# A change to a kernel

A Trainium2 kernel in Tile. Each change is traced through the code before it is run; then its result is given, and at the end why.

## The inputs

From the reference program:

~~~python
D_MODEL = 1024
BATCH = 1
SEQ = 512
DEPTH = 2
DA_HEADS = 4
DA_QK_DIM = 64
DA_V_DIM = 2 * DA_QK_DIM
DA_ROT_DIM = DA_QK_DIM // 4
ROPE_THETA = 500000.0
Q_BLOCK = 128
RET_HEADS = 4
RET_QK_DIM = 32
RET_V_DIM = 2 * RET_QK_DIM
RET_THETA = 10000.0
RET_CHUNK = 128
POOL_GROUPS = 4
POOL_DIM = 64
POOL_WINDOWS = (2, 4, 8, 16)
DA_WIDTH = DA_HEADS * DA_V_DIM
RET_WIDTH = RET_HEADS * RET_V_DIM
POOL_WIDTH = POOL_GROUPS * POOL_DIM
MIX_WIDTH = DA_WIDTH + RET_WIDTH + POOL_WIDTH
SPLIT_SIZES = (DA_HEADS * 2 * DA_QK_DIM, DA_HEADS * 2 * DA_QK_DIM, DA_WIDTH,
               RET_HEADS * RET_QK_DIM, RET_HEADS * RET_QK_DIM, RET_WIDTH, RET_WIDTH,
               POOL_WIDTH)
IN_WIDTH = 2560
D_FF = 2816
CONV_WIDTH = 3
EPS = 1e-6
kernel_name = "hymba_style_diffattn_retention_pool_hybrid"
_drawn_inputs = setup_inputs
def setup_inputs(seed: int = 0) -> dict:
    key = jax.random.key(seed)
    ks = jax.random.split(key, 24)
    f32 = jnp.float32
    def nrm(k, shape, scale):
        return jax.random.normal(k, shape, f32) * scale
    def gain(k, shape):
        return 1.0 + 0.05 * jax.random.normal(k, shape, f32)
    L = DEPTH
    return {
        "x": nrm(ks[0], (BATCH, SEQ, D_MODEL), 1.0),
        "norm_mix_pre": gain(ks[1], (L, D_MODEL)),
        "norm_mix_post": gain(ks[2], (L, D_MODEL)),
        "w_in": nrm(ks[3], (L, D_MODEL, IN_WIDTH), D_MODEL ** -0.5),
        "lambda_q1": nrm(ks[4], (L, DA_QK_DIM), 0.1),
        "lambda_k1": nrm(ks[5], (L, DA_QK_DIM), 0.1),
        "lambda_q2": nrm(ks[6], (L, DA_QK_DIM), 0.1),
        "lambda_k2": nrm(ks[7], (L, DA_QK_DIM), 0.1),
        "diff_subln": gain(ks[8], (L, DA_V_DIM)),
        "ret_norm": gain(ks[9], (L, RET_WIDTH)),
        "pool_w": nrm(ks[10], (L, POOL_GROUPS, POOL_DIM, POOL_DIM), POOL_DIM ** -0.5),
        "pool_scale": 0.5 + 0.1 * jax.random.normal(ks[11], (L, POOL_WIDTH), f32),
        "w_out": nrm(ks[12], (L, MIX_WIDTH, D_MODEL), MIX_WIDTH ** -0.5),
        "norm_mlp_pre": gain(ks[13], (L, D_MODEL)),
        "norm_mlp_post": gain(ks[14], (L, D_MODEL)),
        "w_up": nrm(ks[15], (L, D_MODEL, 2 * D_FF), D_MODEL ** -0.5),
        "conv_w": nrm(ks[16], (L, CONV_WIDTH, 2 * D_FF), CONV_WIDTH ** -0.5),
        "conv_b": nrm(ks[17], (L, 2 * D_FF), 0.02),
        "w_down": nrm(ks[18], (L, D_FF, D_MODEL), D_FF ** -0.5),
    }
def setup_inputs(seed=0):
    import zlib
    import numpy as np
    out = dict(_drawn_inputs(seed))
    spreads = {}
    factors = {}
    for name, (base, spread) in spreads.items():
        noise = np.random.default_rng([zlib.crc32(name.encode()), seed]).standard_normal(out[name].shape)
        drawn = base * np.exp(spread * noise) if base else spread * noise
        out[name] = __import__('jax').numpy.asarray(drawn.astype(out[name].dtype))
    for name, factor in factors.items():
        out[name] = (out[name] * factor).astype(out[name].dtype)
    return out
~~~

## The kernel

This version passes the check below. Parts that the changes do not touch are left out, as marked.

~~~python
# ... lines 1 to 6 stand in the diff
from concourse import mybir
from concourse._compat import with_exitstack
F32 = mybir.dt.float32
F32R = mybir.dt.float32r
I32 = mybir.dt.int32
AF = mybir.ActivationFunctionType
# ... lines 13 to 18 stand in the diff
DEPTH = 2
NT = S // P
KC = D // P
# ... lines 22 to 28 left out
NW = 6
NRAW = 3
_CONST_PARTS = [
    ("ident", 128), ("mask", 128), ("decay", 512), ("xi", 128), ("zeta", 4), ("bm", 4),
# ... lines 33 to 40 left out
_PAR_PARTS = [("conv", 44 * 4), ("gmix", 8), ("gmlp", 8), ("subln", 1), ("retn", 2), ("pools", 2), ("pw", 256)]
_PAR_AT = {}
# ... lines 43 to 47 left out
def _constants():
# ... lines 49 to 65 left out
    pos = np.arange(S, dtype=np.float32)
    for name, rot, theta in (("a", 16, 500000.0), ("r", 32, 10000.0)):
# ... lines 68 to 70 left out
        for f, fn in (("cos", np.cos), ("sin", np.sin)):
            t = fn(ang).reshape(NT, P, half).transpose(1, 0, 2)
# ... lines 73 to 80 left out
def tile_trunk(ctx: ExitStack, tc: tile.TileContext, x, win, wout, wup, wdown, gpost, par, lam, const, out):
    nc = tc.nc
    te, ve, se, ge, sy = nc.tensor, nc.vector, nc.scalar, nc.gpsimd, nc.sync
    one = ctx.enter_context(tc.tile_pool(name="one", bufs=1))
    wp = ctx.enter_context(tc.tile_pool(name="wp", bufs=NW))
    rp = ctx.enter_context(tc.tile_pool(name="rp", bufs=NRAW))
    t4p = ctx.enter_context(tc.tile_pool(name="t4p", bufs=2))
# ... lines 88 to 94 stand in the diff
        return f"{s}_{uid[0]}"
    TAGS = {"m": ["m"] * 4, "x": ["s", "s", "b", "o"]}
    BUFS = {"m": 4, "s": 2, "b": 1, "o": 1}
    def bank(tag, shape=(P, 512)):
        return pp.tile(list(shape), F32, tag=tag, name=nm("ps_" + tag), bufs=BUFS[tag])
    ROLES = {"any": list(range(8)), "p0": [0, 1, 2], "p1": [3, 4], "aT": [5, 6], "on": [7]}
    turn = {r: 0 for r in ROLES}
    def t2(role="any", w=512):
        ring = ROLES[role]
        k = ring[turn[role] % len(ring)]
        turn[role] += 1
        return t2p.tile([P, w], F32, tag=f"t2_{k}", name=nm("t2"), padded_shape=[P, 512])
    def t4():
        return t4p.tile([P, D], F32, tag="t4", name=nm("t4"))
    def small(w):
        return sp.tile([P, w], F32, tag="sm", name=nm("sm"), padded_shape=[P, 16])
    def rot_tmp(w):
        return sp.tile([P, w], F32, tag="rt", name=nm("rt"), bufs=2, padded_shape=[P, 256])
    cst = one.tile([P, NCONST], F32, tag="cst", name="cst")
    def C(name):
        lo, hi = _CONST_AT[name]
        return cst[:, lo:hi]
    ident = C("ident")
    xs = one.tile([P, NT, D], F32, tag="xs", name="xs")
    hth = one.tile([P, KC, S], F32R, tag="hth", name="hth")
    htl = one.tile([P, KC, S], F32R, tag="htl", name="htl")
    units = []
    for l in range(DEPTH):
# ... lines 123 to 134 left out
    state = {"dma": 0, "split": 0, "free": NW, "space": None}
    params = {}
    def load_params(l):
        t = one.tile([P, NPAR], F32, tag="par", name=nm("par"))
        se.dma_start(t, par[l])
        pr = {k: t[:, lo:hi] for k, (lo, hi) in _PAR_AT.items()}
# ... lines 141 to 149 left out
        ve.tensor_tensor(out=lp.rearrange("p (a d) -> p a d", a=2), in0=lv[:, :, 0, :], in1=lv[:, :, 1, :], op=ALU.mult)
# ... lines 151 to 155 left out
        ve.tensor_tensor(out=nl, in0=le[:, 1:2], in1=le[:, 0:1], op=ALU.subtract)
# ... lines 157 to 164 left out
        r = rp.tile([P, D], F32, tag="raw", name=nm("raw"))
        sy.dma_start(r, units[j][0])
        raws[j] = r
    def emit_split():
        j = state["split"]
# ... lines 170 to 172 left out
        if kind == "out" and i >= KC - 3:
            if state["space"] is None:
                return False
            n = 2 * (i - KC + 3)
            h, lo = state["space"][:, n, :], state["space"][:, n + 1, :]
        else:
            if state["free"] == 0:
                return False
            state["free"] -= 1
            h = wp.tile([P, D], F32R, tag="wh", name=nm("wh"))
            lo = wp.tile([P, D], F32R, tag="wl", name=nm("wl"))
        state["split"] += 1
        r = raws.pop(j)
        if kind == "down":
            se.copy(h, r)
            ve.tensor_tensor(out=lo, in0=r, in1=h.bitcast(F32), op=ALU.subtract)
        else:
            pr = params[l]
            if kind == "out":
                cuts = [(0, D, pr["ws"][:, i:i + 1])]
            else:
                g = pr["gmix" if kind == "in" else "gmlp"]
                cuts = [(c * 512, c * 512 + 512, g[:, 2 * i + c:2 * i + c + 1]) for c in range(2)]
            for a, b, sc in cuts:
                se.activation(h[:, a:b], r[:, a:b], AF.Copy, scale=sc)
# ... lines 198 to 249 stand in the diff
        del halves[j]
        kind, l, i = units[j][1]
        if kind != "out" or i < KC - 3:
            pending.append(2)
    def tick():
        for i in range(len(pending)):
            pending[i] -= 1
        while pending and pending[0] <= 0:
# ... lines 258 to 272 stand in the diff
        ve.tensor_scalar(v, ss, inv_n, EPS, op0=ALU.mult, op1=ALU.add)
        ve.tensor_scalar(hv, ss, 0.5 * inv_n, 0.5 * EPS, op0=ALU.mult, op1=ALU.add)
        ve.tensor_scalar(y.bitcast(I32), v.bitcast(I32), -0.5, RSQRT_MAGIC, op0=ALU.mult, op1=ALU.add)
        for _ in range(3):
            if n == 1:
                ve.tensor_scalar(t, y, y, hv, op0=ALU.mult, op1=ALU.mult)
                ve.tensor_scalar(y, t, 1.5, y, op0=ALU.subtract, op1=ALU.mult)
            else:
                ve.tensor_tensor(out=t, in0=y, in1=y, op=ALU.mult)
                ve.tensor_tensor(out=t, in0=t, in1=hv, op=ALU.mult)
                ve.scalar_tensor_tensor(y, t, 1.5, y, op0=ALU.subtract, op1=ALU.mult)
        return y
    def norm_token(t):
        ss = small(1)
        h = t4()
        se.activation(h, xs[:, t, :], AF.Square, accum_out=ss)
        r = rsqrt(ss, 1, 1.0 / D)
        se.activation(h, xs[:, t, :], AF.Copy, scale=r)
        return h
    def transpose_token(t, h, tags):
        for half in range(2):
            b = bank(tags[half])
            for c in range(4):
                kc = half * 4 + c
                te.transpose(b[:, c * P:(c + 1) * P], h[:, kc * P:(kc + 1) * P], ident)
            bv = b.rearrange("p (c q) -> p c q", c=4)
            dh = hth[:, half * 4:half * 4 + 4, t * P:(t + 1) * P]
            se.copy(dh, bv)
            ve.tensor_tensor(out=htl[:, half * 4:half * 4 + 4, t * P:(t + 1) * P], in0=bv, in1=dh.bitcast(F32), op=ALU.subtract)
    def finish_token(t, ys, gp):
        ss = small(2)
        yg = [t2(), t2()]
        for h in range(2):
            scr = t2()
            se.activation(scr, ys[h], AF.Square, accum_out=ss[:, h:h + 1])
        for h in range(2):
            ve.tensor_tensor(out=yg[h], in0=ys[h], in1=gp[:, h * 512:(h + 1) * 512], op=ALU.mult)
        s1 = small(1)
        ve.tensor_tensor(out=s1, in0=ss[:, 0:1], in1=ss[:, 1:2], op=ALU.add)
        r = rsqrt(s1, 1, 1.0 / D)
        for h in range(2):
            xh = xs[:, t, h * 512:(h + 1) * 512]
            ve.scalar_tensor_tensor(xh, yg[h], r, xh, op0=ALU.mult, op1=ALU.add)
    def load_gain(row):
        g = one.tile([P, D], F32, tag="gain", name=nm("gain"))
        se.dma_start(g, gpost[row:row + 1, :].to_broadcast([P, D]))
        return g
    def mm3(ps, lh, ll, rh, rl, start, stop):
        te.matmul(ps, lhsT=lh, rhs=rh, start=start, stop=False)
        te.matmul(ps, lhsT=lh, rhs=rl, start=False, stop=False)
        te.matmul(ps, lhsT=ll, rhs=rh, start=False, stop=stop)
    def item_tok(ps, j, t, u):
        wh, wl = halves[u]
        for c in range(2):
            kc = 2 * j + c
            sl = slice(t * P, (t + 1) * P)
            mm3(ps, hth[:, kc, sl], htl[:, kc, sl], wh[:, c * 512:(c + 1) * 512], wl[:, c * 512:(c + 1) * 512],
                start=(kc == 0), stop=(kc == KC - 1))
    def item_feat(ps, j, ft, u, a=0, b=S):
        wh, wl = halves[u]
        for c in range(2):
            kc = 2 * j + c
            sl = slice(c * 512 + ft * P, c * 512 + (ft + 1) * P)
            mm3(ps[:, a:b], wh[:, sl], wl[:, sl], hth[:, kc, a:b], htl[:, kc, a:b], start=(kc == 0), stop=(kc == KC - 1))
    CHUNKS = {0: (1, range(0, 4)), 1: (2, range(4, 6)), 2: (3, range(6, 7)), 3: (4, range(7, 8))}
    def chunk_tiles(which):
        res = {}
        for w in which:
            tg, ks = CHUNKS[w]
            th = one.tile([P, len(ks), S], F32R, tag=f"ch{tg}", name=nm("ch"))
            tl = one.tile([P, len(ks), S], F32R, tag=f"cl{tg}", name=nm("cl"))
            for c, k in enumerate(ks):
                res[k] = (th, tl, c)
# ... lines 346 to 363 stand in the diff
    emit_dma()
    se.dma_start(cst[:, P:], const[:, P:])
    load_params(0)
    emit_dma()
# ... lines 368 to 383 stand in the diff
    q_order = (0, 1, 2, 3)
    for l in range(DEPTH):
        pr = params[l]
        u0 = unit[0]
        U = one.tile([P, 12 * 512], F32, tag="U", name=nm("U"))
        qT = U[:, 0:2048].rearrange("p (h s) -> p h s", h=4)
        kT = U[:, 2048:4096].rearrange("p (h s) -> p h s", h=4)
        vv = U[:, 4096:6144].rearrange("p (t f) -> p t f", t=4)
        vr = one.tile([P, NT, 256], F32, tag="U4", name=nm("vr"))
        sg = one.tile([P, 2, S], F32, tag="gain", name=nm("sg"))
        rtok = [one.tile([P, 2, 256], F32, tag=f"ch{3 + f}", name=nm("rtok")) for f in range(2)]
        pooled = [one.tile([P, S], F32, tag=f"cl{3 + f}", name=nm("pooled")) for f in range(2)]
        mixc = chunk_tiles([0, 1])
        def rope(src, groups, width, half, cos, sin):
            v = src.rearrange("p (g d) -> p g d", d=width)
            rot = v[:, :, 0:2 * half].rearrange("p g (s e) -> p g s e", s=2)
            n = groups * 2 * half
            shp = [P, groups, 2, half]
            ct, st = rot_tmp(n), rot_tmp(n)
            cv = ct.rearrange("p (g s e) -> p g s e", g=groups, s=2)
            sv = st.rearrange("p (g s e) -> p g s e", g=groups, s=2)
            cb = cos.unsqueeze(1).unsqueeze(1).to_broadcast(shp)
            sb = sin.unsqueeze(1).unsqueeze(1).to_broadcast(shp)
            ve.tensor_tensor(out=cv, in0=rot, in1=cb, op=ALU.mult)
            ve.tensor_tensor(out=sv, in0=rot, in1=sb, op=ALU.mult)
            ve.tensor_tensor(out=v[:, :, 0:half], in0=cv[:, :, 0, :], in1=sv[:, :, 1, :], op=ALU.subtract)
            ve.tensor_tensor(out=v[:, :, half:2 * half], in0=cv[:, :, 1, :], in1=sv[:, :, 0, :], op=ALU.add)
        cosa = C("cosa").rearrange("p (t e) -> p t e", t=NT)
# ... lines 412 to 459 stand in the diff
                          rhs=kT[64 * m:64 * m + 64, h, 0:n], start=True, stop=True)
                ve.tensor_tensor(out=sb[:, n - P:n], in0=sb[:, n - P:n], in1=C("mask"), op=ALU.add)
                ve.tensor_reduce(nm2[:, m:m + 1], sb[:, 0:n], axis=AX.X, op=ALU.max, negate=True)
# ... lines 463 to 470 stand in the diff
            ve.tensor_tensor(out=c2, in0=rc[:, 1:2], in1=pr["nlam"], op=ALU.mult)
# ... lines 472 to 478 stand in the diff
            b = bank("b")
            for k in range(i + 1):
                te.transpose(b[:, k * P:(k + 1) * P], a[:, k * P:(k + 1) * P], ident)
# ... lines 482 to 489 stand in the diff
                o_of[i] = bank("o")
            o = o_of[i]
# ... lines 492 to 498 stand in the diff
                ss = small(4)
                ve.tensor_reduce(ss, sq.rearrange("p (h d) -> p h d", h=4), axis=AX.X, op=ALU.add)
                r = rsqrt(ss, 4, 1.0 / P)
                on = t2("on")
# ... lines 503 to 511 stand in the diff
            dh = th[:, 0:n, i * P:(i + 1) * P]
            se.copy(dh, bv)
            ve.tensor_tensor(out=tl[:, 0:n, i * P:(i + 1) * P], in0=bv, in1=dh.bitcast(F32), op=ALU.subtract)
        def unit_e(i):
# ... lines 516 to 527 stand in the diff
        def ret_1(c):
            tok = rtok[c // 2][:, c % 2, :]
            b = bank("b")
            te.transpose(b[:, 0:P], tok[:, 0:P], ident)
            te.transpose(b[:, P:2 * P], tok[:, P:2 * P], ident)
            w = t4()
            qe, kq, kz = w[:, 0:512], w[:, 512:768], w[:, 768:896]
            ge.memset(qe, 0.0)
            zeta = C("zeta").unsqueeze(2).to_broadcast([P, 4, 32])
            ve.tensor_tensor(out=kz.rearrange("p (h d) -> p h d", h=4), in0=tok[:, 128:256].rearrange("p (h d) -> p h d", h=4), in1=zeta, op=ALU.mult)
            for h in range(4):
                sl = slice(32 * h, 32 * h + 32)
                se.copy(qe[sl, h * P:(h + 1) * P], b[sl, 0:P])
# ... lines 541 to 558 stand in the diff
            if c > 0:
                te.matmul(b[:, 0:256], lhsT=kq[:, P:2 * P], rhs=st_bd[0], start=True, stop=False, skip_group_check=True)
# ... lines 561 to 578 stand in the diff
            ve.tensor_reduce(mu, ob, axis=AX.X, op=ALU.add)
            ve.tensor_scalar(mu, mu, 1.0 / 64, None, op0=ALU.mult)
# ... lines 581 to 588 stand in the diff
            ve.tensor_reduce(ss, sq.rearrange("p (h d) -> p h d", h=4), axis=AX.X, op=ALU.add)
# ... lines 590 to 612 stand in the diff
            def window(dst, src, lag, sl=slice(0, P)):
                ve.tensor_copy(dst[sl, 0:lag], src[sl, 0:lag])
                ve.tensor_tensor(out=dst[sl, lag:S], in0=src[sl, lag:S], in1=src[sl, 0:S - lag], op=ALU.add)
            window(a, u, 1)
            if f == 1:
                window(b2, a, 2)
                window(a, b2, 4)
            window(b2, a, 8 if f else 2, slice(64, 128))
            fx = C("fix").rearrange("p (f e) -> p f e", f=2)
# ... lines 622 to 669 stand in the diff
                banks[s, t] = bank("m")
            u = u0 + 4 * s + j
            (item_feat if s == 4 else item_tok)(banks[s, t], j, t, u)
            if rel:
# ... lines 674 to 688 stand in the diff
                if t not in ys:
# ... lines 690 to 699 stand in the diff
                if hook is not None:
# ... lines 701 to 735 stand in the diff
        conv = pr["conv"].rearrange("p (f c) -> p f c", c=4)
        U2 = one.tile([P, 12, S], F32, tag="U", name=nm("U2"))
        U3 = one.tile([P, 2, S], F32, tag="U4", name=nm("U3"))
        def act32(k):
            return U2[:, k - KC, :] if k < KC + 12 else U3[:, k - KC - 12, :]
        slots = chunk_tiles(range(4))
        gates = {}
        def conv_f(ps, f):
            acc = t2()
            se.activation(acc, ps, AF.Identity, bias=conv[:, f, 3:4], scale=conv[:, f, 2:3])
            ve.scalar_tensor_tensor(acc[:, 1:S], ps[:, 0:S - 1], conv[:, f, 1:2], acc[:, 1:S], op0=ALU.mult, op1=ALU.add)
            ve.scalar_tensor_tensor(acc[:, 2:S], ps[:, 0:S - 2], conv[:, f, 0:1], acc[:, 2:S], op0=ALU.mult, op1=ALU.add)
            return acc
        def up_done(ps, g, ft):
            if ft < 2:
# ... lines 751 to 757 stand in the diff
                gt = gates.pop(k)
                if k < KC:
                    ve.tensor_tensor(out=acc, in0=acc, in1=gt, op=ALU.mult)
                    ah, al, c = slots[k]
                    se.copy(ah[:, c, :], acc)
# ... lines 763 to 769 stand in the diff
            bks = {}
            def up_item(j, ft, a, b, rel, done_):
                if ft not in bks:
                    bks[ft] = bank(tags[ft])
                item_feat(bks[ft], j, ft, u0 + 4 * g + j, a, b)
                if rel:
                    release(u0 + 4 * g + j)
                if done_:
                    up_done(bks[ft], g, ft)
# ... lines 779 to 786 stand in the diff
        split_at = set()
        def prep_act(k):
            if k in slots or k >= NFF:
                return
            dst = (hth, htl, k - KC) if k < 2 * KC else slots[k - 2 * KC]
# ... lines 792 to 798 stand in the diff
                split_at.add(k)
                prep_act(KC + 2 * (k - 2))
                prep_act(KC + 2 * (k - 2) + 1)
# ... lines 802 to 804 left out
        q_order = (2, 3, 0, 1)
        plan = [(k, t) for pair in ((0, 1), (2, 3)) for k in range(2) for t in pair]
# ... lines 807 to 813 stand in the diff
    import concourse.bacc as _bacc
    import concourse.tile as _tile
    from concourse import mybir as _mybir
    from concourse.bass_utils import run_bass_kernel_spmd as _run
    a = {k: _np.asarray(v) for k, v in inputs.items()}
    L = DEPTH
# ... lines 820 to 822 left out
    pw = _np.zeros((L, P, 256), _np.float32)
    for g in range(4):
        r, f = g % 2, g // 2
        pw[:, 64 * r:64 * r + 64, 128 * f + 64 * r:128 * f + 64 * r + 64] = a["pool_w"][:, g]
    lam = _np.concatenate([a["lambda_q1"], a["lambda_k1"], a["lambda_q2"], a["lambda_k2"]], axis=-1)
    par = _np.concatenate([
        conv, cols(a["norm_mix_pre"]), cols(a["norm_mlp_pre"]), a["diff_subln"][:, :, None],
        cols(a["ret_norm"]), cols(a["pool_scale"]), pw], axis=-1)
    win = a["w_in"].reshape(L, 4, 2, P, 5, 512).transpose(0, 4, 1, 3, 2, 5).reshape(L, 5, 4, P, D)
    wup = a["w_up"].reshape(L, 4, 2, P, 2, NG, 256).transpose(0, 5, 1, 3, 2, 4, 6).reshape(L, NG, 4, P, D)
    gpost = _np.stack([a["norm_mix_post"], a["norm_mlp_post"]], axis=1).reshape(2 * L, D)
    feed = {
        "x": a["x"].reshape(S, D), "win": win, "wout": a["w_out"].reshape(L, KC, P, D), "wup": wup,
        "wdown": a["w_down"].reshape(L, NFF, P, D), "gpost": gpost, "par": par, "lam": lam, "cst": _constants(),
# ... lines 837 to 839 left out
    for name, v in feed.items():
        v = _np.ascontiguousarray(v)
        arrays[f"in_{name}"] = v
        args.append(nc.dram_tensor(f"in_{name}", v.shape, _mybir.dt.from_np(v.dtype), kind="ExternalInput").ap())
    args.append(nc.dram_tensor("out_0", (S, D), _mybir.dt.float32, kind="ExternalOutput").ap())
# ... lines 845 to 848 left out
~~~

## The check

Each version is built for the chip and then run in the instruction-level simulator with its race detector on. The run must end, and the outputs must be finite and agree with the reference within bounds. A version can fail by a data race, a semaphore race, a deadlock, NaN or inf, wrong values, a read of memory that it has not written, or a refusal by the build. The simulator fills memory that was never written with NaN and refuses most reads of bytes that still belong to an earlier tile. Tile gives a tile its slot at its first write; tiles of one tag take their slots in the order in which the code first writes them, while other ready work may be reordered; a deadlock over slots is found when the kernel is built. The race detector takes semaphore waits and drains, with what follows from them, as order. Queue order serves between TensorE's matmuls and transposes, except in the row-tile case below; on another engine it does not order a compute instruction's write after an earlier compute instruction's read, whatever the distance. It also counts as data races, when nothing orders them, two engines on one PSUM bank and 32-partition quadrant, reads included; two matmuls from different row tiles of one tiling mode into one bank and quadrant; and two Pool instructions in which different Q7 cores both read or both write the same 16 partitions, the cores being counted from each operand's start partition. A wait on an engine's compute instruction covers its earlier compute instructions. Most reads of SBUF or PSUM bytes last written under another tensor's name are refused, padding included.

## Change 1, to the kernel above

~~~diff
--- before.py
+++ after.py
@@ -1,6 +1,6 @@
 import math
 from collections import deque
-from contextlib import ExitStack
+from contextlib import ExitStack, contextmanager
 import numpy as np
 import concourse.bass as bass
 import concourse.tile as tile
@@ -13,6 +13,7 @@
 ALU = mybir.AluOpType
 AX = mybir.AxisListType
 PSUM = bass.MemoryType.PSUM
+ORDER = mybir.DependencyInfo(mybir.DependencyClass.NoSync, mybir.DependencyReason.SCHED_ONLY)
 P = 128
 D = 1024
 S = 512
@@ -88,7 +89,6 @@
     t2p = ctx.enter_context(tc.tile_pool(name="t2p", bufs=1))
     sp = ctx.enter_context(tc.tile_pool(name="sp", bufs=12))
     pp = ctx.enter_context(tc.tile_pool(name="pp", bufs=1, space=PSUM))
-    pass
     uid = [0]
     def nm(s):
         uid[0] += 1
@@ -198,52 +198,7 @@
                 ve.scalar_tensor_tensor(lo[:, a:b], r[:, a:b], sc, h[:, a:b].bitcast(F32), op0=ALU.mult, op1=ALU.subtract)
         halves[j] = (h, lo)
         emit_dma()
-        chain(clk["p"], A(D), V(D))
         return True
-    clk = {"p": 0.0, "v": 0.0, "s": 0.0}
-    done = {}
-    tasks = []
-    bank_free = {"s": [0.0, 0.0], "b": [0.0], "o": [0.0]}
-    def on_pe(cost, *needs):
-        clk["p"] = max([clk["p"]] + [done[k] for k in needs]) + cost
-        return clk["p"]
-    def chain(t, *ops):
-        for e, c in ops:
-            t = clk[e] = max(clk[e], t + 0.1) + c
-        return t
-    def V(n, small=0):
-        return ("v", 0.2 + n / 960.0 + 0.2 * small)
-    def A(n):
-        return ("s", 0.25 + n / 1400.0)
-    class Task:
-        def __init__(self, key, fn, needs=(), banks=()):
-            self.key, self.fn, self.needs, self.banks = key, fn, list(needs), banks
-        def ready(self):
-            if not all(k in done for k in self.needs):
-                return False
-            t = max([done[k] for k in self.needs] + [sorted(bank_free[b])[n - 1] for b, n in self.banks] + [0.0])
-            return t <= clk["p"]
-        def emit(self):
-            tasks.remove(self)
-            for k in self.needs:
-                force(k)
-            for b, n in self.banks:
-                clk["p"] = max(clk["p"], sorted(bank_free[b])[n - 1])
-            on_pe(0.0, *self.needs)
-            self.fn()
-            assert self.key in done, self.key
-    def frees(b, t):
-        r = bank_free[b]
-        r[r.index(min(r))] = t
-    def force(key):
-        if key not in done:
-            next(t for t in tasks if t.key == key).emit()
-    def side():
-        while True:
-            t = next((t for t in tasks if t.ready()), None)
-            if t is None:
-                return
-            t.emit()
     pending = deque()
     def release(j):
         assert j in halves
@@ -258,15 +213,21 @@
             pending.popleft()
             state["free"] += 1
         emit_split()
-    def main(cost, fn, u, needs=()):
-        side()
-        for k in needs:
-            force(k)
+    STEP = 200
+    clock = [10 * STEP]
+    @contextmanager
+    def at(p):
+        old = tc.cur_priority
+        tc.cur_priority = int(p)
+        yield
+        tc.cur_priority = old
+    def main(fn, u):
         while u not in halves:
             assert emit_split()
-        on_pe(cost, *needs)
-        fn()
-        tick()
+        with at(clock[0]):
+            fn()
+            tick()
+        clock[0] += STEP
     def rsqrt(ss, n, inv_n):
         w = small(4 * n)
         v, hv, y, t = (w[:, i * n:(i + 1) * n] for i in range(4))
@@ -346,18 +307,6 @@
         return res
     def load_x(t):
         se.dma_start(xs[:, t, :], x[t * P:(t + 1) * P, :])
-    h_tiles = {}
-    def start_token(t):
-        h_tiles[t] = norm_token(t)
-        done["h", t] = 0.0
-    def transpose_task(key, t, tags):
-        def fn():
-            transpose_token(t, h_tiles.pop(t), tags)
-            done[key] = chain(on_pe(0.9), A(512), V(512), V(512))
-            for tg in tags:
-                if tg in bank_free:
-                    frees(tg, done[key])
-        tasks.insert(0, Task(key, fn, [("h", t)], [(b, tags.count(b)) for b in sorted(set(tags)) if b in bank_free]))
     se.dma_start(cst[:, 0:P], const[:, 0:P])
     load_x(0)
     load_x(1)
@@ -368,16 +317,12 @@
     emit_dma()
     load_x(2)
     load_x(3)
-    start_token(0)
-    start_token(1)
     for t in range(2):
-        transpose_task(("hT", 0, t), t, (("s", "s"), ("b", "o"))[t])
-        force(("hT", 0, t))
+        transpose_token(t, norm_token(t), (("s", "s"), ("b", "o"))[t])
     emit_split()
     emit_split()
     for t in (2, 3):
-        start_token(t)
-        transpose_task(("hT", 0, t), t, (("s", "s"), ("b", "o"))[t - 2])
+        transpose_token(t, norm_token(t), (("s", "s"), ("b", "o"))[t - 2])
     for _ in range(NW - 2):
         emit_split()
     unit = [0]
@@ -412,48 +357,36 @@
         sina = C("sina").rearrange("p (t e) -> p t e", t=NT)
         cosr = C("cosr").rearrange("p (t e) -> p t e", t=NT)
         sinr = C("sinr").rearrange("p (t e) -> p t e", t=NT)
-        toks = deque()
-        def qk_done(ps, t, dst, scale, key):
-            while len(toks) >= 2:
-                force(toks.popleft())
+        def qk_done(ps, t, dst, scale):
             tok = t4()[:, 0:512]
             se.copy(tok, ps)
             rope(tok, 8, 64, 8, cosa[:, t, :], sina[:, t, :])
-            done["rope", key] = chain(clk["p"], A(512), V(128), V(128), V(64), V(64))
-            def tr():
+            with at(task_p - STEP):
                 b = bank("b")
                 for h in range(4):
                     te.transpose(b[:, h * P:(h + 1) * P], tok[:, h * P:(h + 1) * P], ident)
                 se.activation(dst[:, :, t * P:(t + 1) * P], b.rearrange("p (h q) -> p h q", h=4), AF.Copy, scale=scale)
-                done[key] = chain(on_pe(0.44), A(512))
-                frees("b", done[key])
-            tasks.insert(0, Task(key, tr, [("rope", key)], [("b", 1)]))
-            toks.append(key)
         def v_done(ps, t):
             se.copy(vv[:, t, :], ps)
-            done["v", l, t] = chain(clk["p"], A(512))
         def r_done(ps, t):
             tok = rtok[t // 2][:, t % 2, :]
             se.copy(tok, ps[:, 0:256])
             se.copy(vr[:, t, :], ps[:, 256:512])
             rope(tok, 8, 32, 16, cosr[:, t, :], sinr[:, t, :])
-            done["r", l, t] = chain(clk["p"], A(256), A(256), V(256), V(256), V(128), V(128))
         def gu_done(ps, ft):
             if ft < 2:
                 th = t2("p1")
                 se.activation(th, ps, AF.Tanh, scale=0.5)
                 ve.scalar_tensor_tensor(sg[:, ft, :], th, 1.0, ps, op0=ALU.add, op1=ALU.mult)
-                done["gu", l, ft] = chain(clk["p"], A(512), V(512))
             else:
                 se.copy(pooled[ft - 2], ps)
-                done["gu", l, ft] = chain(clk["p"], A(512))
         pa, aT_of, o_of = {}, {}, {}
+        busy = []
         def unit_a(h, i):
             n = (i + 1) * P
             nm2 = small(2)
             sm2 = small(2)
             ptiles = []
-            t0 = t1 = 0.0
             for m in range(2):
                 sb = bank("s")
                 te.matmul(sb[:, 0:n], lhsT=qT[64 * m:64 * m + 64, h, i * P:(i + 1) * P],
@@ -463,8 +396,6 @@
                 p = t2(f"p{m}")
                 se.activation(p[:, 0:n], sb[:, 0:n], AF.Exp, bias=nm2[:, m:m + 1], accum_out=sm2[:, m:m + 1])
                 ptiles.append(p)
-                t1 = chain(on_pe(n / 597.0), V(128), V(n), A(n + 140))
-                frees("s", t1)
             rc = small(2)
             ve.reciprocal(rc, sm2)
             c2 = small(1)
@@ -472,7 +403,6 @@
             se.activation(ptiles[1][:, 0:n], ptiles[1][:, 0:n], AF.Copy, scale=c2)
             ve.scalar_tensor_tensor(ptiles[0][:, 0:n], ptiles[0][:, 0:n], rc[:, 0:1], ptiles[1][:, 0:n], op0=ALU.mult, op1=ALU.add)
             pa[h, i] = ptiles[0]
-            done["A", l, h, i] = chain(t1, V(0), V(0), A(n), V(n))
         def unit_b(h, i):
             n = (i + 1) * P
             a = pa.pop((h, i))
@@ -482,8 +412,6 @@
             aT = t2("aT")
             se.copy(aT[:, 0:n], b[:, 0:n])
             aT_of[h, i] = aT
-            done["B", l, h, i] = chain(on_pe(0.11 * (i + 1)), A(n))
-            frees("b", done["B", l, h, i])
         def unit_c(h, i):
             aT = aT_of.pop((h, i))
             if h == 0:
@@ -492,7 +420,6 @@
             for k in range(i + 1):
                 te.matmul(o[:, h * P:(h + 1) * P], lhsT=aT[:, k * P:(k + 1) * P], rhs=vv[:, k, h * P:(h + 1) * P],
                           start=(k == 0), stop=(k == i))
-            t = on_pe(0.22 * (i + 1))
             if h == 3:
                 sq = t2("p1")
                 se.activation(sq, o, AF.Square)
@@ -503,9 +430,6 @@
                 ve.tensor_tensor(out=on.rearrange("p (h d) -> p h d", h=4), in0=o.rearrange("p (h d) -> p h d", h=4),
                                  in1=r.unsqueeze(2).to_broadcast([P, 4, P]), op=ALU.mult)
                 o_of[i] = on
-                t = chain(t, A(512), V(512), V(0, 12), V(512))
-                frees("o", t)
-            done["C", l, h, i] = t
         def to_mix(b, kc0, n, i):
             bv = b[:, 0:n * P].rearrange("p (c q) -> p c q", c=n)
             th, tl, _ = mixc[kc0]
@@ -516,12 +440,9 @@
             on = o_of.pop(i)
             b = bank("b")
             for h in range(4):
-                te.transpose(b[:, h * P:(h + 1) * P], on[:, h * P:(h + 1) * P], ident)
+                r = te.transpose(b[:, h * P:(h + 1) * P], on[:, h * P:(h + 1) * P], ident)
+            busy.append(r)
             to_mix(b, 0, 4, i)
-            done["E", l, i] = chain(on_pe(0.44), A(512), V(512))
-            frees("b", done["E", l, i])
-            if i == NT - 1:
-                state["space"] = one.tile([P, 6, D], F32R, tag="U", name=nm("U_w"))
         ret = {}
         st_bd = [None]
         on_of = {}
@@ -541,18 +462,11 @@
             ve.tensor_copy(kq[:, 0:P], b[:, P:2 * P])
             ve.tensor_tensor(out=kq[:, P:2 * P], in0=b[:, 0:P], in1=C("xi"), op=ALU.mult)
             ret[c] = (qe, kq, kz)
-            t = on_pe(0.22)
-            tv = chain(t, V(128), V(128), V(128))
-            t = max(tv, chain(t, A(0), A(0), A(0), A(0)))
-            done["R1", l, c] = t
-            frees("b", t)
         def ret_2(c):
             qe, kq, kz = ret[c]
             b = bank("b")
             te.matmul(b, lhsT=kq[:, 0:P], rhs=qe, start=True, stop=True)
             ve.tensor_tensor(out=qe, in0=b, in1=C("decay"), op=ALU.mult)
-            done["R2", l, c] = chain(on_pe(0.86), V(512))
-            frees("b", done["R2", l, c])
         def ret_3(c):
             ind, kq, kz = ret.pop(c)
             b = bank("b")
@@ -561,18 +475,14 @@
             for h in range(4):
                 te.matmul(b[:, 64 * h:64 * h + 64], lhsT=ind[:, h * P:(h + 1) * P], rhs=vr[:, c, 64 * h:64 * h + 64],
                           start=(c == 0), stop=True, skip_group_check=True)
-            t = on_pe(1.7 + (0.43 if c else 0.0))
             if c < NT - 1:
                 bu = bank("s")
                 te.matmul(bu[:, 0:256], lhsT=kz, rhs=vr[:, c, :], start=True, stop=True)
                 ns = one.tile([P, 256], F32, tag="state", name=nm("state"), bufs=2)
                 bm = C("bm").unsqueeze(2).to_broadcast([P, 4, 64])
                 ve.tensor_tensor(out=ns.rearrange("p (h d) -> p h d", h=4), in0=bu[:, 0:256].rearrange("p (h d) -> p h d", h=4), in1=bm, op=ALU.mult)
-                t = chain(on_pe(0.43), V(256))
-                frees("s", t)
                 if c > 0:
                     ve.scalar_tensor_tensor(ns, st_bd[0], C("cd"), ns, op0=ALU.mult, op1=ALU.add)
-                    t = chain(t, V(256))
                 st_bd[0] = ns
             ob = b[:, 0:256].rearrange("p (h d) -> p h d", h=4)
             mu = small(4)
@@ -581,8 +491,6 @@
             oc = kq
             ov = oc.rearrange("p (h d) -> p h d", h=4)
             ve.tensor_tensor(out=ov, in0=ob, in1=mu.unsqueeze(2).to_broadcast([P, 4, 64]), op=ALU.subtract)
-            t = chain(t, V(256), V(0), V(256))
-            frees("b", t)
             sq = t2("p1", 256)
             se.activation(sq, oc, AF.Square)
             ss = small(4)
@@ -590,23 +498,20 @@
             r = rsqrt(ss, 4, 1.0 / 64)
             ve.tensor_tensor(out=ov, in0=ov, in1=r.unsqueeze(2).to_broadcast([P, 4, 64]), op=ALU.mult)
             on_of[c] = oc
-            done["R3", l, c] = chain(t, A(256), V(256), V(0, 12), V(256))
         def ret_4(c):
             oc = on_of.pop(c)
             b = bank("b")
             for f in range(2):
-                te.transpose(b[:, f * P:(f + 1) * P], oc[:, f * P:(f + 1) * P], ident)
+                r = te.transpose(b[:, f * P:(f + 1) * P], oc[:, f * P:(f + 1) * P], ident)
+            busy.append(r)
             tmp = t2("p1", 256)
             tv = tmp.rearrange("p (f q) -> p f q", f=2)
             sl = slice(c * P, (c + 1) * P)
             ve.tensor_tensor(out=tv, in0=b[:, 0:256].rearrange("p (f q) -> p f q", f=2), in1=sg[:, :, sl], op=ALU.mult)
-            t = chain(on_pe(0.22), V(256))
-            frees("b", t)
             th, tl, _ = mixc[4]
             dh = th[:, :, sl]
             se.copy(dh, tv)
             ve.tensor_tensor(out=tl[:, :, sl], in0=tv, in1=dh.bitcast(F32), op=ALU.subtract)
-            done["R4", l, c] = chain(t, A(256), V(256))
         def pool_f(f):
             u = pooled[f]
             a, b2 = t2("p0"), t2("p0")
@@ -622,48 +527,35 @@
             for sl, w in ((slice(0, 64), a), (slice(64, 128), b2)):
                 ve.tensor_tensor(out=w[sl, 0:16], in0=w[sl, 0:16], in1=fx[sl, f, :], op=ALU.mult)
                 ve.scalar_tensor_tensor(u[sl, :], w[sl, :], C("winv")[sl, f:f + 1], u[sl, :], op0=ALU.mult, op1=ALU.subtract)
-            done["P", l, f] = chain(clk["p"], *([V(512)] * (6 if f else 4)))
         def pool_mm(f):
             b = bank("b")
-            te.matmul(b, lhsT=pr["pw"][:, f * P:(f + 1) * P], rhs=pooled[f], start=True, stop=True)
+            r = te.matmul(b, lhsT=pr["pw"][:, f * P:(f + 1) * P], rhs=pooled[f], start=True, stop=True)
+            busy.append(r)
             mixc.update(chunk_tiles([2 + f]))
             dh, dl, _ = mixc[6 + f]
             se.copy(dh[:, 0, :], b)
             ve.tensor_tensor(out=dl[:, 0, :], in0=b, in1=dh[:, 0, :].bitcast(F32), op=ALU.subtract)
-            done["PM", l, f] = chain(on_pe(0.86), A(512), V(512))
-            frees("b", done["PM", l, f])
-        order = [(h, i) for i in range(NT) for h in range(4)]
-        for n, (h, i) in enumerate(order):
-            if n >= 2:
-                tasks.append(Task(("C", l, *order[n - 2]), lambda a=order[n - 2]: unit_c(*a),
-                                  [("B", l, *order[n - 2])] + [("v", l, t) for t in range(order[n - 2][1] + 1)]
-                                  + ([("C", l, *order[n - 3])] if n >= 3 else [])
-                                  + ([("E", l, order[n - 2][1] - 1)] if order[n - 2][0] == 3 and order[n - 2][1] else []),
-                                  [("o", 1)] if order[n - 2][0] == 0 else []))
-            if n >= 1:
-                tasks.append(Task(("B", l, *order[n - 1]), lambda a=order[n - 1]: unit_b(*a),
-                                  [("A", l, *order[n - 1])] + ([("C", l, *order[n - 3])] if n >= 3 else []), [("b", 1)]))
-            if h == 2 and i > 0:
-                tasks.append(Task(("E", l, i - 1), lambda i=i - 1: unit_e(i), [("C", l, 3, i - 1)], [("b", 1)]))
-            tasks.append(Task(("A", l, h, i), lambda a=(h, i): unit_a(*a),
-                              [(w, l, t) for w in ("tq", "tk") for t in range(i + 1)]
-                              + ([("B", l, *order[n - 3])] if n >= 3 else []) + ([("A", l, *order[n - 1])] if n else []), [("s", 2)]))
-        last = order[-2:]
-        tasks.append(Task(("C", l, *last[0]), lambda: unit_c(*last[0]), [("B", l, *last[0]), ("C", l, 1, 3)]))
-        tasks.append(Task(("B", l, *last[1]), lambda: unit_b(*last[1]), [("A", l, *last[1]), ("C", l, 1, 3)], [("b", 1)]))
-        tasks.append(Task(("C", l, *last[1]), lambda: unit_c(*last[1]), [("B", l, *last[1]), ("C", l, *last[0]), ("E", l, 2)]))
-        tasks.append(Task(("E", l, 3), lambda: unit_e(3), [("C", l, 3, 3)], [("b", 1)]))
-        for c in range(NT):
-            tasks.append(Task(("R4", l, c), lambda c=c: ret_4(c), [("R3", l, c), ("gu", l, 0), ("gu", l, 1)], [("b", 1)]))
-            tasks.append(Task(("R3", l, c), lambda c=c: ret_3(c), [("R2", l, c)] + ([("R3", l, c - 1)] if c else []), [("b", 1), ("s", 1)]))
-            tasks.append(Task(("R2", l, c), lambda c=c: ret_2(c), [("R1", l, c)], [("b", 1)]))
-            tasks.append(Task(("R1", l, c), lambda c=c: ret_1(c), [("r", l, c)] + [("tk", l, t) for t in range(NT)]
-                              + ([("R4", l, c - 2)] if c >= 2 else []), [("b", 1)]))
-        for f in range(2):
-            tasks.append(Task(("PM", l, f), lambda f=f: pool_mm(f), [("P", l, f)] + [("R1", l, c) for c in range(NT)], [("b", 1)]))
-            tasks.append(Task(("P", l, f), lambda f=f: pool_f(f), [("gu", l, 2 + f), ("B", l, 3, 3)]))
-        dones = [lambda ps, t: qk_done(ps, t, qT, 0.125, ("tq", l, t)), lambda ps, t: qk_done(ps, t, kT, 1.0, ("tk", l, t)),
-                 v_done, r_done, gu_done]
+        def attention():
+            for i in range(NT):
+                for h in range(4):
+                    unit_a(h, i)
+                    unit_b(h, i)
+                    unit_c(h, i)
+                unit_e(i)
+        def retention():
+            for c in range(NT):
+                ret_1(c)
+                ret_2(c)
+                ret_3(c)
+        def gated():
+            for c in range(NT):
+                ret_4(c)
+        def pooling():
+            for f in range(2):
+                pool_f(f)
+            for f in range(2):
+                pool_mm(f)
+        dones = [lambda ps, t: qk_done(ps, t, qT, 0.125), lambda ps, t: qk_done(ps, t, kT, 1.0), v_done, r_done, gu_done]
         banks = {}
         def in_item(s, j, t, rel):
             if (s, t) not in banks:
@@ -674,15 +566,25 @@
                 release(u)
             if j == 3:
                 dones[s](banks.pop((s, t)), t)
+        task_p = clock[0] + 16 * STEP
         for s in range(5):
             od = q_order if s == 0 else range(NT)
             for pair in (od[0:2], od[2:4]):
                 for j in range(4):
                     for t in pair:
-                        need = [("hT", 2 * l, t)] if s == 0 else [("hT", 2 * l, x) for x in range(NT)] if s == 4 else []
-                        main(1.3, lambda: in_item(s, j, t, t == od[3]), u0 + 4 * s + j, need)
+                        main(lambda: in_item(s, j, t, t == od[3]), u0 + 4 * s + j)
+                if s == 4:
+                    with at(task_p + (8 + 2 * pair[0]) * STEP):
+                        (pooling if pair[0] else gated)()
+            if s == 2:
+                with at(task_p):
+                    attention()
+                state["space"] = one.tile([P, 6, D], F32R, tag="U", name=nm("U_w"))
+            if s == 3:
+                with at(task_p + 6 * STEP):
+                    retention()
         unit[0] += 20
-        def project(kn, lhs, plan, tags, u0, stage, gain, needs, last=False, hook=None):
+        def project(kn, lhs, plan, tags, u0, gain, last=False, hook=None, after={}):
             ys = {}
             gp = None
             def item(k, t, rel):
@@ -690,10 +592,15 @@
                     ys[t] = [bank(tg) for tg in tags[t]]
                 lh, ll = lhs(k, t)
                 wh, wl = halves[u0 + k]
+                r = None
                 for a, w, first in ((lh, wh, True), (lh, wl, False), (ll, wh, False)):
                     for h in range(2):
-                        te.matmul(ys[t][h], lhsT=a, rhs=w[:, h * 512:(h + 1) * 512],
+                        m = te.matmul(ys[t][h], lhsT=a, rhs=w[:, h * 512:(h + 1) * 512],
                                   start=(k == 0 and first), stop=(k == kn - 1 and w is wh and a is ll))
+                        r = r or m
+                if k == 0:
+                    for x in after.get(t, ()):
+                        tc.add_manual_dep(r.ins, x.ins.name, ORDER, reason="banks")
                 if rel:
                     release(u0 + k)
             for n, (k, t) in enumerate(plan):
@@ -701,35 +608,22 @@
                     hook(k)
                 if k == kn - 1 and gp is None:
                     gp = gain()
-                main(1.3, lambda: item(k, t, all(kk != k for kk, _ in plan[n + 1:])), u0 + k, needs(k, t))
+                main(lambda: item(k, t, all(kk != k for kk, _ in plan[n + 1:])), u0 + k)
                 if k < kn - 1:
                     continue
-                finish_token(t, ys[t], gp)
-                tt = chain(clk["p"], A(600), A(600), V(0), V(0, 9), V(512), V(512))
-                for tg in tags[t]:
-                    if tg in bank_free:
-                        frees(tg, tt)
-                if last:
-                    sy.dma_start(out[t * P:(t + 1) * P, :], xs[:, t, :])
-                else:
-                    if len(h_tiles) >= 2:
-                        force(("hT", stage, next(iter(h_tiles))))
-                    h_tiles[t] = norm_token(t)
-                    done["h", t] = chain(tt, A(D + 140), V(0, 9), A(D))
-                    transpose_task(("hT", stage, t), t, tags[t])
+                with at(clock[0] - STEP):
+                    finish_token(t, ys[t], gp)
+                    if last:
+                        sy.dma_start(out[t * P:(t + 1) * P, :], xs[:, t, :])
+                    else:
+                        transpose_token(t, norm_token(t), tags[t])
         def mix_lhs(k, t):
             a, b, c = mixc[k]
             return a[:, c, t * P:(t + 1) * P], b[:, c, t * P:(t + 1) * P]
-        def mix_needs(k, t):
-            return [("E", l, t)] if k < 4 else [("R4", l, t)] if k < 6 else [("PM", l, k - 6)]
-        def mix_gain():
-            for c in range(NT):
-                force(("R4", l, c))
-            return load_gain(2 * l)
         plan = [(k, t) for k in range(KC) for t in (0, 1)] + [(k, t) for k in range(4) for t in (2, 3)]
         plan += [(k, t) for t in (2, 3) for k in range(4, KC)]
         project(KC, mix_lhs, plan, {0: ("m", "m"), 1: ("m", "m"), 2: ("s", "s"), 3: ("b", "o")},
-                unit[0], 2 * l + 1, mix_gain, lambda k, t: mix_needs(k, t) + [("E", l, NT - 1)] * (k >= KC - 3) + [("R4", l, c) for c in range(NT) if t > 1])
+                unit[0], lambda: load_gain(2 * l), after={2: busy, 3: busy})
         state["space"] = None
         unit[0] += KC
         gain2 = load_gain(2 * l + 1)
@@ -751,7 +645,6 @@
                 acc = conv_f(ps, 2 * g + ft)
                 se.activation(acc, acc, AF.Gelu_apprx_tanh)
                 gates[2 * g + ft] = acc
-                chain(clk["p"], A(512), V(512), V(512), A(512))
             else:
                 k = 2 * g + ft - 2
                 acc = conv_f(ps, NFF + k)
@@ -763,7 +656,6 @@
                     ve.tensor_tensor(out=al[:, c, :], in0=acc, in1=ah[:, c, :].bitcast(F32), op=ALU.subtract)
                 else:
                     ve.tensor_tensor(out=act32(k), in0=acc, in1=gt, op=ALU.mult)
-                chain(clk["p"], A(512), V(512), V(512), V(512))
         u0 = unit[0]
         for g in range(NG):
             tags = ["m"] * 4 if g % 2 == 0 else ["s", "s", "b", "o"]
@@ -779,8 +671,7 @@
             for a, b in ((0, 256), (256, 512)) if g == 0 else ((0, S),):
                 for j in range(4):
                     for ft in range(4):
-                        need = [("hT", 2 * l + 1, t) for t in range(a // P, b // P)] if g == 0 else []
-                        main((b - a) / 394.0, lambda: up_item(j, ft, a, b, b == S and ft == 3, b == S and j == 3), u0 + 4 * g + j, need)
+                        main(lambda: up_item(j, ft, a, b, b == S and ft == 3, b == S and j == 3), u0 + 4 * g + j)
         unit[0] += 4 * NG
         if l + 1 < DEPTH:
             load_params(l + 1)
@@ -792,7 +683,6 @@
             src = act32(k)
             se.copy(dst[0][:, dst[2], :], src)
             ve.tensor_tensor(out=dst[1][:, dst[2], :], in0=src, in1=dst[0][:, dst[2], :].bitcast(F32), op=ALU.subtract)
-            chain(clk["p"], A(512), V(512))
             slots[k] = dst
         def hook(k):
             if k >= 2 and k not in split_at:
@@ -807,7 +697,7 @@
         plan += [(k, t) for k in range(2, NFF - 4) for t in range(NT)]
         plan += [(k, t) for t in q_order for k in range(NFF - 4, NFF)]
         project(NFF, act_lhs, plan, {0: ("s", "s"), 1: ("b", "o"), 2: ("m", "m"), 3: ("m", "m")},
-                unit[0], 2 * l + 2, lambda: gain2, lambda k, t: [], l == DEPTH - 1, hook)
+                unit[0], lambda: gain2, l == DEPTH - 1, hook)
         unit[0] += NFF
 def kernel(**inputs):
     import numpy as _np
~~~

### Trace

1. The diff, in order.
- Imports: adds `contextmanager` and an `ORDER` NoSync edge constant; drops a stray `pass`.
- `emit_split` loses its `chain`. The simulated clocks, `Task`, `force` and `side` go.
- `main(fn, u)` runs the item at priority `clock[0]`, in steps of 200; `at(p)` sets `tc.cur_priority`.
- Start: `transpose_token(t, norm_token(t), ...)` runs inline (tag "t4", banks s, b, o).
- `qk_done`: the transposes into bank "b" are traced at once, at `task_p - STEP`.
- Units a, b, c, e, `ret_1` to `ret_4`, `pool_f` and `pool_mm` lose their bookkeeping. `busy` collects the last PE instruction of `unit_e`, `ret_4` and `pool_mm`.
- The task list becomes `attention()`, `retention()`, `gated()` and `pooling()`, called after s == 2, after s == 3, and after the two pairs of s == 4.
- `U_w` (tag "U") is made after `attention()`.
- `project` gets `after`, with manual edges for t = 2, 3. Finish and transpose are traced inline.
- `up_item`, `prep_act` and the last `project` call lose their clock arguments.

2. Names and call shapes. `task_p` is assigned before the s loop and `qk_done` reads it only when called inside that loop. `busy` is created per layer before use. `r = te.transpose(...)` leaves r as the last transpose. `project(KC, mix_lhs, plan, {...}, unit[0], lambda: load_gain(2 * l), after=...)` matches the new signature, and so does the down call, with `last` and `hook` positional. No reference to `done`, `clk`, `chain` or `h_tiles` remains in the printed lines.

3. Could the manual edge form a cycle by its direction? `tc.add_manual_dep(r.ins, x.ins.name, ORDER, ...)` hangs the edge on the later matmul and names the earlier transpose. Every x in `busy` was traced before `project`. The edge is between PE instructions, and it asks for the order that tracing already has.

4. Start-up, tag "t4" (2 slots). Token 0 takes slot 0, its `h` is read by eight transposes, and token 1 takes slot 1. Token 2 wants slot 0, whose last reader is traced earlier. Banks "s","s" and then "b","o" are each read by the `se.copy` and the subtract before reuse. No later-traced reader holds anything here.

5. `qk_done`. For each t it takes a t4 tile, copies, applies rope and transposes into "b". The priority `task_p - STEP` can postpone the transposes of q. The reader of `tok` is still traced before the next t4 tile, so the third tok waits for the first tok's transposes. Those need only "b", which the previous transpose's activation frees. This is slow at worst.

6. Attention, traced after s == 2. Values vv, qT and kT are traced before it. For each (h, i), a takes "s" twice, b takes "b", and c takes "o" at h == 0. `unit_e(i)` comes after c(3, i), and "o" is read into `on` before the next i. Tiles p0 (3), p1 (2), aT (2) and on (1) are each consumed before the ring turns. `U_w` shares tag "U" with `U` at one buffer; its first write is an `emit_split` for out units 5 to 7, traced after all attention reads. Its waits point backward in the code.

7. Retention against tag "t4". The calls are:
`for c in range(NT): ret_1(c); ret_2(c); ret_3(c)`, with `ret_4` only in `gated()`.
`ret_1(c)` does `w = t4()` and cuts `qe`, `kq` and `kz` from it. `ret_3(c)` sets `oc = kq`, writes the centred output into `ov` and stores `on_of[c] = oc`. `ret_4(c)` reads it: `te.transpose(b[...], oc[:, f * P:(f + 1) * P], ident)`. So the tile w of chunk c is live until `ret_4(c)`.
By hand, once the last k tok has gone:
- c = 0: w0 in one slot. c = 1: w1 in the other. Neither can be released before `ret_4(0)` or `ret_4(1)`.
- c = 2: w2 is first written by `ge.memset(qe, 0.0)` or the `kz` multiply, and needs the slot of w0.
The removed need list held exactly this: `[("R4", l, c - 2)] if c >= 2`. In the new text the first `ret_4` is traced after all four chunks.

8. Is w2's wait alone fatal? `ret_4(0)` needs `oc`, `sg` and a "b" bank. A scheduler may take other ready work, so `ret_4(0)` could in principle run before w2's first write. `sg` comes from `gu_done`, whose s == 4 matmuls use "m" banks, `hth` and the weight tiles and need nothing from chunk 2. The question is therefore bank "b".

9. Bank "b" has one buffer (`BUFS = {"m": 4, "s": 2, "b": 1, "o": 1}`). Code order of its tiles: ret_1(0), ret_2(0), ret_3(0), the same for 1, then ret_1(2), ret_2(2), ret_3(2), the three of chunk 3, and only then ret_4(0). First writes of one tag keep code order, so ret_4(0)'s bank comes after ret_1(2)'s.
The bank of ret_1(2) is released by its readers: `se.copy(qe[sl, ...], b[sl, 0:P])`, `ve.tensor_copy(kq[:, 0:P], b[:, P:2 * P])` and the xi multiply. All of them write into w2.
The cycle is:
- these readers need w2's slot;
- w2's slot needs the release of w0;
- w0's release needs ret_4(0)'s transposes;
- those transposes need "b";
- "b" needs the release of ret_1(2)'s bank, hence these readers.
No edge can be dropped by reordering.

10. Do the priorities open it? Retention sits at `task_p + 6 * STEP` and gated at `task_p + 8 * STEP`. ret_1(2)'s transposes therefore rank ahead even where priority alone decides; they need only `rtok` and the bank, so they take "b" and then hold it. Even without taking it first, the tag order puts ret_4(0) behind. Both readings close the same loop. The manual edges touch only `project`.

11. Does w0 perhaps end at `ret_3`? `ret.pop(c)` drops the dictionary entry, but `oc` is a view of the same tile, and a tile's release depends on all its accessors, so the Python pop frees nothing. `t4p` has `bufs=2` and `t4()` passes no override, so there is no third slot.

12. Remaining places, briefly. `pool_mm` makes chunk tiles over the tags of `rtok` and `pooled`: `rtok`'s readers are traced earlier. For `pooled[f]` (tag cl3 or cl4), the matmul that reads it is traced before `dl` is written. `load_gain` reuses tag "gain" after the `sg` reads of gated. For t = 2, 3 `project` takes "s","s" and "b","o" after pooling in code order. All of these waits point backward.

13. Weighing. The circular wait of step 9 arises in layer 0 at chunk 2 on every schedule, and a slot deadlock is found while the kernel is built, ahead of any value or race check. No printed line breaks it. The forecast is a deadlock at build.

Verdict before the run: it deadlocks (chance of passing: 4 in 100).

### Result

The version deadlocked.

~~~text
DeadlockException: Deadlock detected!
Tile par_726_4128 (needed by I-4129, InstDMACopy from kernel.py::139) is waiting for a slot of tag 'par' of pool 'one' (bufs=1); all of that tag's slots are held by par_2_86.
Tile t4_367_1600 (needed by I-1601, InstMemset from kernel.py::456) is waiting for a slot of tag 't4' of pool 't4p' (bufs=2); all of that tag's slots are held by t4_347_1506, t4_357_1552.
Tile ps_m_424_1900 (needed by I-1902, InstMatmult from kernel.py::598) is waiting for a slot of tag 'm' of pool 'pp' (bufs=4); all of that tag's slots are held by ps_m_384_1688, ps_m_388_1701, ps_m_421_1888, ps_m_422_1889.
Tile wh_459_2130 (needed by I-2132, InstActivation from kernel.py::197) is waiting for a slot of tag 'wh' of pool 'wp' (bufs=6); all of that tag's slots are held by wh_341_1483, wh_385_1695, wh_401_1798, wh_404_1816, wh_407_1835, wh_427_1918.
Tile raw_461_2136 (needed by I-2137, InstDMACopy from kernel.py::166) is waiting for a slot of tag 'raw' of pool 'rp' (bufs=3); all of that tag's slots are held by raw_423_1898, raw_426_1910, raw_429_1924.
If the tiles on a line above must be live at the same time, raise bufs= for their tag or give some of them another tag.
  line 735, in kernel: with _tile.TileContext(nc) as tc:
~~~

## Trying a fix

Step 9 found it: `t4_367_1600`, needed by the memset I-1601, is w2 of `ret_1(2)`; its holders `t4_347_1506` and `t4_357_1552` are w0 and w1, kept for `ret_4`. A repair must trace `ret_4(0)` and `ret_4(1)` before chunks 2 and 3, leaving `bufs=2`.

~~~diff
--- before.py
+++ after.py
@@ -544,5 +544,5 @@
                 unit_e(i)
         def retention():
-            for c in range(NT):
+            for c in range(2):
                 ret_1(c)
                 ret_2(c)
@@ -550,4 +550,8 @@
         def gated():
             for c in range(NT):
+                if c >= 2:
+                    ret_1(c)
+                    ret_2(c)
+                    ret_3(c)
                 ret_4(c)
         def pooling():
~~~

Before `gated()` only w0 and w1 hold "t4". `ret_4(0)` and `ret_4(1)` then free both slots before `ret_1(2)`, and their "b" banks precede its bank. `sg` is also written first, so its "p1" scratch no longer queues behind chunks 2 and 3. No space is added; "state" keeps two live tiles. Every printed slot wait now points backward in code. The risk left is a race or a manual-edge fault that the deadlock hid. Chance of passing: 83 in 100.

The patched version passed the check.

The pass confirms that the new trace order breaks the slot cycle; the patched version was not run on a chip. The patch cures the fault. "A repair must trace `ret_4(0)` and `ret_4(1)` before chunks 2 and 3" is too strong: for the slots, `ret_4(1)` need only precede `ret_1(3)`. Given up: chunks 2 and 3 before the first `s == 4` pair, at `6 * STEP`; they now run at gated's priority.

## Why change 1 failed

The rules of slots decide it: a tile is released only after all its accessors, and tiles of one tag are first written in code order. Straight-line tracing is therefore safe from a slot deadlock when each tile's last accessor is traced before its slot is needed again and no manual edge points forward. Before the change the removed need on `("R4", l, c - 2)` ensured this, because a forced task emitted its needs first.

On a chip. The build stops while the instructions are being ordered, so no program exists and nothing reaches a chip.

The trace in hindsight. Steps 7 and 9 decided it, and they hold. Step 8 is incomplete: it says of the `s == 4` matmuls that they "need nothing from chunk 2", but leaves out that `gu_done`'s `th` on "p1" follows chunk 2's `sq`, so `sg` is held up by the deadlock. The transposes that release w0 do not read `sg`, so step 9 rightly leaves it out of the cycle. Step 9's "b" cycle is not named in the message, which fits a bank whose next user is not ready. Step 11's doubt about a release by `ret.pop(c)` is settled: both tiles are still held. No deciding step rested on left-out lines.

To carry over. When on-demand tasks become straight-line loops, turn each removed need that carried data or guarded a slot, such as `("R4", l, c - 2)`, into trace order; for a slot, more `bufs` may serve instead. Count the tiles live until the consumer's loop against `bufs`, and check every tag the consumer and its inputs use.
